# A change to a kernel

A Trainium2 kernel in Tile. Each change is traced through the code before it is run; then its result is given, and at the end why.

## The inputs

From the reference program:

~~~python
D_MODEL = 1024
BATCH = 1
SEQ = 512
DEPTH = 1
CONV_WIDTH = 512
CONV_K = 31
HGRN_HEADS = 4
HGRN_DK = 128
HGRN_DV = 128
HGRN_KW = HGRN_HEADS * HGRN_DK
HGRN_VW = HGRN_HEADS * HGRN_DV
CHUNK = 64
MEM_LEN = 256
XA_HEADS = 4
XA_HEAD_DIM = D_MODEL // XA_HEADS
N_GROUPS = 4
EXPERTS_PER_GROUP = 8
N_EXPERTS = N_GROUPS * EXPERTS_PER_GROUP
TOP_K = 2
D_FF = 512
EPS = 1e-6
ROUTER_BIAS_SCALE = 0.01
_COLS = (CONV_WIDTH, CONV_WIDTH, HGRN_KW, HGRN_KW, HGRN_VW, HGRN_VW, D_MODEL, D_MODEL)
IN_COLS = sum(_COLS)
SPLITS = [sum(_COLS[:i]) for i in range(1, len(_COLS))]
kernel_name = 'hybrid_conv_hgrn2_xattn_hmoe_layer'
_drawn_inputs = setup_inputs
def setup_inputs(seed: int = 0) -> dict:
    key = jax.random.key(seed)
    ks = iter(jax.random.split(key, 32))
    def nrm(shape, fan_in):
        return jax.random.normal(next(ks), shape, jnp.float32) * (fan_in ** -0.5)
    def gain(shape):
        return 1.0 + 0.02 * jax.random.normal(next(ks), shape, jnp.float32)
    def small(shape, scale):
        return scale * jax.random.normal(next(ks), shape, jnp.float32)
    L = DEPTH
    return {
        'x': jax.random.normal(next(ks), (BATCH, SEQ, D_MODEL), jnp.float32),
        'mem': jax.random.normal(next(ks), (BATCH, MEM_LEN, D_MODEL), jnp.float32),
        'norm_mix_g': gain((L, D_MODEL)),
        'w_in': nrm((L, D_MODEL, IN_COLS), D_MODEL),
        'conv_w': nrm((L, CONV_K, CONV_WIDTH), CONV_K),
        'conv_b': small((L, CONV_WIDTH), 0.02),
        'conv_ln_g': gain((L, CONV_WIDTH)),
        'conv_ln_b': small((L, CONV_WIDTH), 0.02),
        'conv_w_out': nrm((L, CONV_WIDTH, D_MODEL), CONV_WIDTH),
        'hgrn_lb_logits': small((L + 1, HGRN_KW), 0.5),
        'hgrn_onorm_g': gain((L, HGRN_DV)),
        'hgrn_w_out': nrm((L, HGRN_VW, D_MODEL), HGRN_VW),
        'w_mix_out': nrm((L, D_MODEL, D_MODEL), D_MODEL),
        'norm_xa_g': gain((L, D_MODEL)),
        'norm_mem_g': gain((L, D_MODEL)),
        'xa_w_q': nrm((L, D_MODEL, D_MODEL), D_MODEL),
        'xa_w_k': nrm((L, D_MODEL, D_MODEL), D_MODEL),
        'xa_w_v': nrm((L, D_MODEL, D_MODEL), D_MODEL),
        'xa_w_o': nrm((L, D_MODEL, D_MODEL), D_MODEL),
        'norm_ffn_g': gain((L, D_MODEL)),
        'router_group_w': nrm((L, D_MODEL, N_GROUPS), D_MODEL),
        'router_group_b': small((L, N_GROUPS), ROUTER_BIAS_SCALE),
        'router_expert_w': nrm((L, D_MODEL, N_EXPERTS), D_MODEL),
        'router_expert_b': small((L, N_EXPERTS), ROUTER_BIAS_SCALE),
        'moe_w_gate': nrm((L, N_EXPERTS, D_MODEL, D_FF), D_MODEL),
        'moe_w_up': nrm((L, N_EXPERTS, D_MODEL, D_FF), D_MODEL),
        'moe_w_down': nrm((L, N_EXPERTS, D_FF, D_MODEL), D_FF),
        'final_norm_g': gain((D_MODEL,)),
    }
def setup_inputs(seed=0):
    import zlib
    import numpy as np
    out = dict(_drawn_inputs(seed))
    spreads = {}
    factors = {'norm_mix_g': 3.029,
     'conv_b': 2.827,
     'conv_ln_g': 12.345,
     'conv_ln_b': 14.28,
     'hgrn_onorm_g': 5.244,
     'norm_xa_g': 8.0,
     'norm_mem_g': 4.897,
     'router_group_b': 44.264,
     'router_expert_b': 38.504,
     'final_norm_g': 9.73,
     'norm_ffn_g': 8.0}
    for name, (base, spread) in spreads.items():
        noise = np.random.default_rng([zlib.crc32(name.encode()), seed]).standard_normal(out[name].shape)
        drawn = base * np.exp(spread * noise) if base else spread * noise
        out[name] = jnp.asarray(drawn.astype(out[name].dtype))
    for name, factor in factors.items():
        out[name] = (out[name] * factor).astype(out[name].dtype)
    return out
~~~

## The kernel

This version passes the check below. Parts that the changes do not touch are left out, as marked.

~~~python
from contextlib import ExitStack
import numpy as np
import concourse.bacc as bacc
import concourse.bass as bass
import concourse.tile as tile
from concourse import bass_utils, mybir
from concourse._compat import with_exitstack
from concourse.bass import ds
F32 = mybir.dt.float32
F32R = mybir.dt.float32r
BF16 = mybir.dt.bfloat16
I32 = mybir.dt.int32
U8 = mybir.dt.uint8
AF = mybir.ActivationFunctionType
OP = mybir.AluOpType
AX = mybir.AxisListType
PSUM = bass.MemoryType.PSUM
SP, ACT, DVE = mybir.EngineType.SP, mybir.EngineType.Activation, mybir.EngineType.DVE
EPS = 1e-6
BIG = 1e30
T = 512
D = 1024
NB = 4
CW = 512
NH = 4
TAPS = 31
MEM = 256
NE = 32
FF = 512
LEVELS = (64, 32, 16, 8, 4, 2, 1)
NST = 4
HEAVY = 4
MIDS = 10
NTL = 16
SLACK = 3000
LA = 16
class Meter:
    def __init__(self, engine, cost):
        self.engine, self.cost, self.clock = engine, cost, 0.0
    def __getattr__(self, name):
        f = getattr(self.engine, name)
        def call(*args, **kw):
            out = args[0] if args else kw["out"]
            self.clock += self.cost(out, kw)
            return f(*args, **kw)
        return call
def free_size(ap):
    return int(np.prod(ap.shape[1:]))
def dve_cost(out, kw):
    return 160 + 1.05 * free_size(out)
def act_cost(out, kw):
    return 200 + 0.72 * free_size(out)
def no_cost(out, kw):
    return 0
def pe_cost(out, kw):
    n = free_size(out)
    if kw.get("lhsT") is not None and kw["lhsT"].dtype == F32R:
        return 0.42 * n if n >= 256 else 213
    return 1.68 * n if kw.get("lhsT") is not None else 110
@with_exitstack
def tile_layer(ctx, tc, x, mem, norm_mix_g, w_in, conv_w, conv_b, conv_ln_g, conv_ln_b, conv_w_out,
# ... lines 62 to 68 left out
    V, S, G, PE = meters
    def dump(name, ap):
        if dbg and name in dbg:
            nc.sync.dma_start(out=dbg[name], in_=ap)
# ... lines 73 to 77 left out
    const = ctx.enter_context(tc.tile_pool(name="const", bufs=1))
    keep = ctx.enter_context(tc.tile_pool(name="keep", bufs=1))
    pool = ctx.enter_context(tc.tile_pool(name="pool", bufs=3))
    psum = ctx.enter_context(tc.tile_pool(name="psum", bufs=8, space=PSUM))
    ctx.enter_context(tc.manual_schedule())
    def unit(name, dt=F32):
        return pool.tile([128, 2048], dt, name=name, tag="u", bufs=16)
    def side(name):
        return pool.tile([128, 1024], F32, name=name, tag="x", bufs=2)
    def q4(name, dt=F32, tag="o"):
        return pool.tile([128, 1024], dt, name=name, tag=tag, bufs=4 if tag == "o" else 3)
    def bank(name):
        return psum.tile([128, 512], F32, name=name, tag="b")
    plan = []
    def plan_t(w, c0, ncols, nk):
        for c in range(c0, c0 + ncols, 256):
            for k in range(0, nk, 4):
                plan.append((w, k, 4, c, 256))
    def plan_n(w, c0, ncols):
        for c in range(c0, c0 + ncols, 512):
            for k in range(0, 8, 2):
                plan.append((w, k, 2, c, 512))
    raws, splits, used = [], [], [0]
    RAW, SPL, WIDE = 4, 3, 16
    extra = []
    def push_raw():
# ... lines 104 to 116 left out
        raw = pool.tile([128, 1024], F32, name="raw", tag="raw", bufs=2)
# ... lines 118 to 120 left out
    def push_split(lo_eng=None):
        i = len(splits)
        while len(raws) <= i:
            push_raw()
        nk = plan[i][2]
        hi, lo = q4("wh", F32R, "wh"), q4("wl", F32R, "wl")
        raw = raws[i][:, i % 2 * 1024:][:, :1024] if i < WIDE else raws[i]
        S.copy(out=hi, in_=raw)
        (lo_eng or (V if i < WIDE and i % 2 else G)).tensor_tensor(out=lo, in0=raw, in1=hi.bitcast(F32), op=OP.subtract)
        splits.append(tuple(t.rearrange("p (k c) -> p k c", k=nk) for t in (hi, lo)))
    def ahead(i, spl=SPL):
        while len(splits) < min(i + spl, len(plan)):
            push_split()
        while len(raws) < min(i + (RAW if i >= WIDE else RAW + 2), len(plan)):
            push_raw()
        if extra:
            extra.pop(0)()
    def chunk(spl=SPL):
        i = used[0]
        used[0] += 1
        ahead(i, spl)
        return splits[i]
    threads = []
    done = set()
    def now():
        return max(m.clock for m in meters[:2])
    def pump():
        t0 = meters[3].clock
        for m in meters[:2]:
            m.clock = max(m.clock, t0)
        for t in list(threads):
            while meters[0].clock < meters[3].clock + SLACK and t[1] <= meters[3].clock:
                if not step(t):
                    break
    def step(t):
        try:
            t[1] = next(t[0]) or 0
        except StopIteration:
            threads.remove(t)
            return False
        return t[1] >= 0
    def drain(t=None):
        while threads if t is None else t in threads:
            step(t or threads[0])
    def start_thread(gen):
        t = [gen, 0]
        threads.append(t)
        return t
    def until(name):
        while name not in done:
            yield -1
    def mm3(ps, a, b, start, stop):
        if len(b[0].shape) == 3:
            ps = ps.rearrange("p (b t) -> p b t", t=128)
        PE.matmul(ps, lhsT=a[0], rhs=b[0], start=start, stop=False)
        PE.matmul(ps, lhsT=a[0], rhs=b[1], start=False, stop=False)
        PE.matmul(ps, lhsT=a[1], rhs=b[0], start=False, stop=stop)
    def gemm_t(ncols, nk, act, n, evac, parts=1, mid=None):
        for c in range(0, ncols, 256):
# ... lines 180 to 194 left out
            if parts > 1:
                m = n // parts
                for q in range(parts):
# ... lines 198 to 204 left out
                    if mid and q < parts - 1:
                        mid()
    def gemm_n(act, blocks, evac, stagger=False, mid=None, after={}):
        pss = [bank("pn") for _ in range(blocks)]
        def part(j, w, b):
            for kk in range(2):
                k = 2 * j + kk
                mm3(pss[b], [t[:, b * 128:(b + 1) * 128] for t in act(k)], [t[:, kk, :] for t in w],
                    k == 0, k == 7)
# ... lines 214 to 249 left out
    xs = keep.tile([128, NB, D], F32, name="xs")
# ... lines 251 to 255 left out
    for _ in range(2):
# ... lines 257 to 260 left out
        extra.append(lambda b=b: nc.sync.dma_start(out=xs[:, b, :], in_=x[b * 128:(b + 1) * 128, :]))
# ... lines 262 to 264 left out
    def carve(n, dt=F32):
        a = ca[:, cat[0]:cat[0] + n]
        cat[0] += n
        assert cat[0] <= 1024
        return a
# ... lines 270 to 274 left out
    ident = const.tile([128, 128], F32, name="ident")
    G.affine_select(ident, ones, pattern=[[1, 128]], compare_op=OP.is_equal, fill=0.0, base=0,
                    channel_multiplier=-1)
    identr = const.tile([128, 128], F32R, name="identr")
    V.tensor_copy(out=identr, in_=ident)
    onesr = const.tile([128, 128], F32R, name="onesr")
    V.tensor_copy(out=onesr, in_=ones)
    st = const.tile([128, 96], F32, name="st")
    def rsqrt_steps(v, y, t):
        V.tensor_scalar(y.bitcast(I32), v.bitcast(I32), 1, None, op0=OP.arith_shift_right)
        yield
        V.tensor_scalar(y.bitcast(I32), y.bitcast(I32), -1.0, float(0x5F3759DF), op0=OP.mult, op1=OP.add)
        yield
        for _ in range(3):
            V.scalar_tensor_tensor(t, y, -0.5, v, op0=OP.mult, op1=OP.mult)
            yield
            V.tensor_tensor(out=t, in0=t, in1=y, op=OP.mult)
            yield
            V.scalar_tensor_tensor(y, t, 1.5, y, op0=OP.add, op1=OP.mult)
            yield
    def rsqrt(ssq, y, t, n):
        V.tensor_scalar(ssq, ssq, 1.0 / n, EPS, op0=OP.mult, op1=OP.add)
        for _ in rsqrt_steps(ssq, y, t):
            pass
# ... lines 299 to 317 left out
    def act_pair(name, dt=F32R):
        hi = [unit(name + "h", dt) for _ in range(2)]
        lo = [unit(name + "l", dt) for _ in range(2)]
        hv, lv = ([t.rearrange("p (k t) -> p k t", k=4) for t in s] for s in (hi, lo))
        return hv, lv
    def taker(pair):
        return lambda k: (pair[0][k // 4][:, k % 4, :], pair[1][k // 4][:, k % 4, :])
    def transposed(src, k0, dst_h, dst_l):
        ps = bank("px")
        for k in range(4):
            PE.transpose(ps[:, k * 128:(k + 1) * 128], src[:, (k0 + k) * 128:(k0 + k + 1) * 128], ident)
        pv = ps.rearrange("p (k t) -> p k t", k=4)
        S.copy(out=dst_h, in_=pv)
        V.tensor_tensor(out=dst_l, in0=pv, in1=dst_h.bitcast(F32), op=OP.subtract)
    memT = [unit("memT", F32R).rearrange("p (k t) -> p k t", k=8) for _ in range(2)]
    gmem = tmp[:, 1152:1160]
    pg = bank("pg")
# ... lines 335 to 352 left out
    def act_m(k):
        return memT[0][:, k, :], memT[1][:, k, :]
    vec_at, at, small = {}, 0, []
# ... lines 356 to 365 left out
    def vec(name, i, n=1):
        return vecs[:, vec_at[name] + i:vec_at[name] + i + n]
# ... lines 368 to 373 left out
    trib = const.tile([128, 128], BF16, name="trib")
    onesb = const.tile([128, 128], BF16, name="onesb")
    it1 = const.tile([128, 128], F32, name="it1")
    dn = const.tile([128, 4], F32, name="dn")
    e_row = const.tile([128, 32], F32, name="e_row")
    e_col = const.tile([128, 1], I32, name="e_col")
    kc = const.tile([64, 8], F32, name="kc")
    R2 = const.tile([64, 64], F32, name="R2")
    base = const.tile([64, 32], F32, name="base")
    wr = const.tile([128, 8, 36], F32, name="wr")
    br = const.tile([128, 36], F32, name="br")
    gfn = const.tile([128, 8], F32, name="gfn")
    Mb = const.tile([128, 4, 32], BF16, name="Mb")
    ids = const.tile([1, 32], I32, name="ids")
    cnts = const.tile([1, 32], F32, name="cnts")
    PCo = const.tile([128, 4, 64], F32, name="PCo")
    tli = const.tile([1, 2 * NTL + 1], I32, name="tli")
# ... lines 391 to 466 left out
    def ev_key(i, ps):
        if i == 0:
            first_key.append(ps)
            return
        if i == 1:
            pr = bank("pr")
            PE.matmul(pr[:, :256], lhsT=ones, rhs=diag, start=True, stop=True)
            V.tensor_copy(out=rmem, in_=pr[:, :256])
            V.tensor_tensor(out=keyT[:, 0, :], in0=first_key[0], in1=rmem, op=OP.mult)
        V.tensor_tensor(out=keyT[:, i, :], in0=ps, in1=rmem, op=OP.mult)
    def ev_val(b, ps):
        S.activation(valN[:, b, c * 512:(c + 1) * 512], ps, AF.Copy, scale=st[:, 66 + b:67 + b])
# ... lines 479 to 482 left out
    def u4(name, dt=F32):
        return unit(name, dt).rearrange("p (c t) -> p c t", c=4)
# ... lines 485 to 488 left out
    def ev_f(i, ps):
        S.activation(cum[:, i, :], ps, AF.Tanh, scale=0.5)
        V.tensor_scalar(kT[:, i, :], cum[:, i, :], fa[:, 4 + i:5 + i], fa[:, i:i + 1], op0=OP.mult, op1=OP.add)
        V.tensor_scalar(cum[:, i, :], cum[:, i, :], fa[:, i:i + 1], fa[:, 8 + i:9 + i], op0=OP.mult, op1=OP.add)
    gemm_t(512, 8, act_h, T, ev_f)
    def ev_silu2(dst, name):
        def ev(i, ps):
            S.activation(dst[:, i, :], ps, AF.Tanh, scale=0.5)
            V.scalar_tensor_tensor(dst[:, i, :], dst[:, i, :], 1.0, ps, op0=OP.add, op1=OP.mult)
            if i == 3:
                done.add(name)
        return ev
    state = {}
    ohl = []
    def hgrn_state():
        ST, qe, ke, elast = (state[n] for n in ("ST", "qe", "ke", "elast"))
        hs = q4("hs")[:, :512].rearrange("p (h v) -> p h v", h=4)
        oN = u4("oN")
        ssq, y, t = st[:, 16:32], st[:, 32:48], st[:, 48:64]
        sq = q4("sq")
        for b in range(NB):
            po = bank("po")
# ... lines 511 to 516 left out
            if b < NB - 1:
                pk = bank("pk")
                for h in range(NH):
                    PE.transpose(pk[:, h * 128:(h + 1) * 128], ke[:, h, b * 128:(b + 1) * 128], ident)
                kn = q4("kn")[:, :512]
                S.copy(out=kn, in_=pk)
                yield now()
# ... lines 524 to 527 left out
                if b == 0:
                    V.tensor_copy(out=hs, in_=pst.rearrange("p (h v) -> p h v", h=4))
                else:
                    for h in range(NH):
                        V.scalar_tensor_tensor(hs[:, h, :], hs[:, h, :], elast[:, h * 4 + b:h * 4 + b + 1],
# ... lines 533 to 552 left out
            V.scalar_tensor_tensor(gT[:, h, :], ps, vec("on", 0), gT[:, h, :], op0=OP.mult, op1=OP.mult)
# ... lines 554 to 557 left out
    def hgrn_scores():
# ... lines 559 to 563 left out
        ST = u4("ST")
        state["ST"] = ST
        G.memset(ST, 0.0)
        def scores(li, left, right, at):
            for b in range(NB):
# ... lines 569 to 573 left out
                if li == 7:
                    V.copy_predicated(ST[:, b, :].rearrange("p (h t) -> p h t", h=4),
                                      masks[:, li:li + 1, :].to_broadcast([128, 4, 128]),
                                      ps.rearrange("p (h t) -> p h t", h=4))
                else:
                    m = LEVELS[li]
                    to, mask, sc = (t.rearrange("p (n two m) -> p n two m", two=2, m=m)[:, :, 1, :]
# ... lines 581 to 586 left out
        for li, m in enumerate(LEVELS):
# ... lines 588 to 594 left out
            if prev is None:
                yield from until("q")
            else:
                yield from scores(li - 1, prev, prev, at)
            V.tensor_tensor(out=zv[:, :, 0, :], in0=zv[:, :, 0, :], in1=kv[:, :, 0, :], op=OP.mult)
# ... lines 600 to 607 left out
        elast = const.tile([128, 16], F32, name="elast")
# ... lines 609 to 624 left out
    def col_sum(pair, name):
        ps = bank(name)
        for c in range(4):
            for j in range(2):
                PE.matmul(ps, lhsT=onesr, rhs=pair[j][:, c, :], start=c + j == 0, stop=c == 3 and j == 1)
        return ps
    def conv():
        cv = u4("cv")
        chl.extend((u4("ch", F32R), u4("cl", F32R)))
        def split_col(src, c):
            S.copy(out=chl[0][:, c, :], in_=src[:, c, :])
            V.tensor_tensor(out=chl[1][:, c, :], in0=src[:, c, :], in1=chl[0][:, c, :].bitcast(F32), op=OP.subtract)
# ... lines 637 to 652 left out
        pmu = col_sum(chl, "pmu")
        mu = q4("mu")[:, :512]
        S.activation(mu, pmu, AF.Copy, scale=1.0 / CW)
        sq = u4("sq")
# ... lines 657 to 664 left out
        pvar = col_sum(chl, "pvar")
        ln = q4("ln")
        y, t = ln[:, :512], ln[:, 512:]
        v = mu
# ... lines 669 to 674 left out
        for _ in range(3):
# ... lines 676 to 693 left out
        def ev_cg(i, ps):
            S.activation(uT[:, 2 * c + i, :], ps, AF.Tanh, scale=0.5)
        def ev_ca(i, ps):
            V.scalar_tensor_tensor(uT[:, 2 * c + i, :], uT[:, 2 * c + i, :], 1.0, ps, op0=OP.add, op1=OP.mult)
            done.add(("u", 2 * c + i))
# ... lines 699 to 706 left out
    def ev_gate(i, ps):
        w, i = i // 8, i % 8
        if i % 4 == 0:
            gates[w][i // 4] = u4("gate")
        S.activation(gates[w][i // 4][:, i % 4, :], ps, AF.Tanh, scale=0.5)
    gemm_t(2 * D, 8, act_h, T, ev_gate)
    drain(t_sc)
    def ev_rec(i, ps):
        t = gates[1][i // 4][:, i % 4, :]
        V.scalar_tensor_tensor(t, t, 1.0, ps, op0=OP.add, op1=OP.mult)
# ... lines 717 to 719 left out
    def ev_conv(i, ps):
        t0, t1 = (gates[w][i // 4][:, i % 4, :] for w in range(2))
        V.scalar_tensor_tensor(t0, t0, 1.0, ps, op0=OP.add, op1=OP.mult)
        V.tensor_tensor(out=t0, in0=t0, in1=t1, op=OP.add)
        h, l = (mT[j][i // 4][:, i % 4, :] for j in range(2))
        S.copy(out=h, in_=t0)
        G.tensor_tensor(out=l, in0=t0, in1=h.bitcast(F32), op=OP.subtract)
    gemm_t(D, 4, lambda k: (chl[0][:, k, :], chl[1][:, k, :]), T, ev_conv)
    gxa = q4("gxa")
    nc.sync.dma_start(out=gxa, in_=norm_xa_g.to_broadcast([128, D]))
    h2T = [[unit("h2", F32R).rearrange("p (b k t) -> p b k t", b=4, k=4) for _ in range(2)] for _ in range(2)]
    def resid(b, c, ps, half, col):
        t = xs[:, b, c * 512:(c + 1) * 512]
        V.scalar_tensor_tensor(t, ps, half, t, op0=OP.mult, op1=OP.add)
        sq = q4("sq")
        S.activation(sq[:, :512], t, AF.Square, accum_out=st[:, col + 4 * c + b:col + 4 * c + b + 1])
    xg = [unit("xg").rearrange("p (b d) -> p b d", b=NB) for _ in range(2)]
    def gained(b, c, eng):
        eng.tensor_tensor(out=xg[c][:, b, :], in0=xs[:, b, c * 512:(c + 1) * 512], in1=gxa[:, c * 512:(c + 1) * 512],
                          op=OP.mult)
    def h2_piece(b, c):
        transposed(xg[c][:, b, :], 0, h2T[0][c][:, b], h2T[1][c][:, b])
    def h2_first():
        for b in range(NB):
            gained(b, 0, G)
        yield now() + 5000
        for b in range(NB):
            h2_piece(b, 0)
            yield now()
    gemm_n(taker(mT), NB, lambda b, ps: resid(b, 0, ps, 0.5, 64))
    start_thread(h2_first())
    def ev_mix(b, ps):
        resid(b, 1, ps, 0.5, 64)
        gained(b, 1, V)
        if b:
            h2_piece(b - 1, 1)
    KV = {}
    def split_kv(h):
        t = unit("kv", F32R).rearrange("p (i two m) -> p i two m", i=4, two=2)
        for i, src in ((0, keyT[:, h * 2:h * 2 + 2, :]), (2, valN[:, :, h * 256:(h + 1) * 256])):
            S.copy(out=t[:, i], in_=src)
            V.tensor_tensor(out=t[:, i + 1], in0=src, in1=t[:, i].bitcast(F32), op=OP.subtract)
        KV[h] = t
# ... lines 763 to 767 left out
    def rest_of_h2():
        h2_piece(3, 1)
        V.tensor_tensor(out=st[:, 64:68], in0=st[:, 64:68], in1=st[:, 68:72], op=OP.add)
        rsqrt(st[:, 64:68], rq, st[:, 72:76], D)
        V.tensor_scalar(nrq, rq, -1.0 / 16.0, None, op0=OP.mult)
        V.tensor_scalar(rq, rq, 1.0 / 16.0, None, op0=OP.mult)
    mx, sm = st[:, 0:16], st[:, 16:32]
    oT = act_pair("oT")
    def act_q(k):
        return [h2T[i][k // 4][:, :, k % 4, :] for i in range(2)]
    PT = {}
    def scores(h, q2):
        Ps = q4("P").rearrange("p (b m) -> p b m", b=4)
        for b2 in range(2):
            ps = bank("psc")
# ... lines 783 to 799 left out
    def probs_t(h, Ps):
        PT[h] = unit("PT", F32R).rearrange("p (i c t) -> p i c t", i=2, c=2)
        for mc in range(2):
            ps = bank("ppt")
            for b in range(NB):
                PE.transpose(ps[:, b * 128:(b + 1) * 128], Ps[:, b, mc * 128:(mc + 1) * 128], ident)
            S.copy(out=PT[h][:, 0, mc, :], in_=ps)
            V.tensor_tensor(out=PT[h][:, 1, mc, :], in0=ps, in1=PT[h][:, 0, mc, :].bitcast(F32), op=OP.subtract)
    def pv_out(h):
        for k in range(2):
            i = h * 2 + k
            ps = bank("pot")
            for mc in range(2):
                mm3(ps, [KV[h][:, 2 + j, mc, k * 128:(k + 1) * 128] for j in range(2)],
                    [PT[h][:, j, mc, :] for j in range(2)], mc == 0, mc == 1)
            hi, lo = (oT[j][i // 4][:, i % 4, :] for j in range(2))
            S.copy(out=hi, in_=ps)
            V.tensor_tensor(out=lo, in0=ps, in1=hi.bitcast(F32), op=OP.subtract)
    Ps = {}
    for h in range(NH):
        q2 = [q4("q2", F32R).rearrange("p (k t) -> p k t", k=2) for _ in range(2)]
        def ev_q(i, ps):
            S.copy(out=q2[0][:, i, :], in_=ps)
            V.tensor_tensor(out=q2[1][:, i, :], in0=ps, in1=q2[0][:, i, :].bitcast(F32), op=OP.subtract)
        if h:
            gemm_t(256, 8, act_q, T, ev_q)
        else:
            gemm_t(256, 8, act_q, T, ev_q, parts=2, mid=rest_of_h2)
        if h > 0:
            probs_t(h - 1, Ps[h - 1])
        Ps[h] = scores(h, q2)
        if h < NH - 1:
            split_kv(h + 1)
        if h > 0:
            pv_out(h - 1)
    eviews = [w.rearrange("e (p k) c -> e p (k c)", k=k) for w, k in ((moe_w_gate, 8), (moe_w_up, 8), (moe_w_down, 4))]
    heavy = [[(NE - 1 - i, 32), (NST + i, 96)] for i in range(HEAVY)]
    mids = [*range(2, NST), *range(NST + HEAVY, NST + HEAVY + MIDS)]
    light = list(range(NST + HEAVY + MIDS, NE - HEAVY))
    triple = [[(mids[i], 64), (light[2 * i], 32), (light[2 * i + 1], 32)] for i in range(len(light) // 2)]
    rest = [(o, 64) for o in mids[len(triple):]]
    rest = [rest[i:i + 2] for i in range(0, len(rest), 2)]
    t, h, r = (iter(v) for v in (triple, heavy, rest[::-1]))
    blocks = [[(0, 64), (1, 64)]] + [next({"t": t, "h": h, "r": r}[c]) for c in "tthrhtrhtrhrt"]
    assert sorted(o for blk in blocks for o, cap in blk) == list(range(NE))
    nblk = len(blocks)
    def segments(p):
        res, s0 = [], 0
        for j, (o, cap) in enumerate(blocks[p]):
            off = 0
            while off < cap:
                n = 32 if s0 % 64 or cap - off < 64 else 64
                res.append((s0, n, j, off))
                s0, off = s0 + n, off + n
        return res
    def slots(p):
        return sum(cap for o, cap in blocks[p])
    eidx = [None] * NE
    loaded = {}
    def load_unit(src, i, name):
        u = unit(name)
        n = 2048 if nload[0] < 6 * NE - 1 else 1024
        for c in range(0, 2048, n):
            nc.sync.dma_start(out=u[:, c:c + n], in_=src[:, i * 2048 + c:i * 2048 + c + n])
        return u
    def load_halves(src, i, name):
        ts = []
        for h in range(2):
            tag = HALVES[nload[0]][h]
            ts.append(pool.tile([128, 1024], F32, name=name, tag=tag, bufs={"o": 4, "x": 2, "raw": 2}.get(tag, 3)))
            c = i * 2048 + h * 1024
            nc.sync.dma_start(out=ts[h], in_=src[:, c:c + 1024])
        return ts
    def rows_of(u, kk, n):
        if isinstance(u, list):
            u, kk, n = u[kk // (n // 2)], kk % (n // 2), n // 2
        return u.rearrange("p (k c) -> p k c", k=n)[:, kk, :]
    def expert_src(which, o):
        e = o if o < NST else eidx[o]
        v = eviews[which]
        return v[e] if isinstance(e, int) else v[ds(e, 1)].rearrange("e p c -> p (e c)")
    def loader():
        for p, blk in enumerate(blocks):
            for w in range(3):
                loaded[p, w] = [[] for _ in blk]
        for p, blk in enumerate(blocks):
            order = [(p, w, i, j) for w in range(3) for i in range(2) for j in range(len(blk))]
            if p == 0:
                late = order.pop()
            if p == 1:
                g0, g1, u0, u1, d0, d1 = order[0::3]
                order = [*EARLY[:2], d0, late, g0, d1, EARLY[2], g1, u0, u1, EARLY[3], *order[1::3], *order[2::3]]
            for q, w, i, j in order:
                if p > 1 and (q, w, i, j) in EARLY:
                    continue
                o = blocks[q][j][0]
                if o >= NST and eidx[o] is None:
                    eidx[o] = nc.values_load(ids[0:1, o:o + 1], engines=[SP], min_val=0, max_val=NE - 1)
                load = load_halves if nload[0] in HALVES else load_unit
                loaded[q, w][j].append(load(expert_src(w, o), i, "w" + "gud"[w]))
                yield
    EARLY = [(2, w, i, 0) for w in range(2) for i in range(2)]
    loads, nload, HALVES = loader(), [0], {
        14: ("wh", "wl"), 15: ("x", "raw"), 18: ("wh", "wl"), 19: ("wh", "wl"), 20: ("o", "o")}
    def load_ahead(n):
        while nload[0] < min(n, 6 * NE):
            next(loads)
            nload[0] += 1
    hb0 = unit("hb").rearrange("p (k t) -> p k t", k=4)
    G.memset(hb0[:, 0, 0:1], 0.0)
    for i in range(2, 12, 2):
        extra.append(lambda i=i: load_ahead(i))
    gemm_n(taker(oT), NB, lambda b, ps: resid(b, 0, ps, 1.0, 32),
           after={0: lambda: probs_t(3, Ps[3]), 1: lambda: pv_out(3)})
    plT, pl = bank("plT"), bank("pl")
    rtmp = q4("rtmp")
    rat = [0]
    def rt(*shape):
        n = int(np.prod(shape))
        a = rtmp[:, rat[0]:rat[0] + n]
        rat[0] += n
        assert rat[0] <= 1024
        if len(shape) == 2:
            a = a.rearrange("p (a b) -> p a b", a=shape[0])
        return a
    lg = rt(4, 36)
    hb1 = {}
    def x2_t(b, half):
        ps = bank("px")
        for k in range(4):
            PE.transpose(ps[:, k * 128:(k + 1) * 128], xs[:, b, (half * 4 + k) * 128:(half * 4 + k + 1) * 128], ident)
        return ps
    def half0():
        for b in range(NB):
            ps = x2_t(b, 0)
            V.tensor_copy(out=hb0[:, :, b * 128:(b + 1) * 128], in_=ps.rearrange("p (k t) -> p k t", k=4))
            yield now()
        for k in range(4):
            PE.matmul(plT[:36, :], lhsT=wr[:, k, :], rhs=hb0[:, k, :], start=k == 0, stop=False, skip_group_check=True)
    def turned(b):
        ps = x2_t(b, 1)
        hb1[b] = q4("hb1")
        S.copy(out=hb1[b][:, 0:512], in_=ps)
    def logits(b):
        sl = slice(b * 128, (b + 1) * 128)
        for k in range(4):
            PE.matmul(plT[:36, sl], lhsT=wr[:, 4 + k, :], rhs=hb1[b][:, k * 128:(k + 1) * 128], start=False,
                      stop=k == 3, skip_group_check=True)
        S.copy(out=hb1[b][:36, 512:640], in_=plT[:36, sl])
    def logits_back(b):
        PE.transpose(pl[:, b * 36:(b + 1) * 36], hb1[b][:36, 512:640], ident[:36, :36])
    def factor(b):
        v, y, t, p = (st[:, c + b:c + b + 1] for c in (32, 36, 40, 44))
        V.scalar_tensor_tensor(v, y, 1.0 / D, v, op0=OP.mult, op1=OP.add)
        yield
        yield from rsqrt_col(v, y, t, p)
# ... lines 956 to 959 left out
    PC = rt(4, 64)
    def route(b):
        def col(t):
            return t[:, b:b + 1]
# ... lines 964 to 988 left out
    def go_on(gens, n=99):
        for _ in range(n):
            for g in gens:
                next(g, None)
    def ev_o(b, ps):
        if b == 0:
            V.tensor_scalar(st[:, 32:36], st[:, 32:36], 1.0 / D, EPS, op0=OP.mult, op1=OP.add)
        if b == 3:
            go_on(ch[0:1], 1)
        if b:
            logits(b - 1)
        resid(b, 1, ps, 1.0, 32)
        if b == 1:
            go_on(ch[0:2], 10)
        if b == 2:
            go_on(ch[0:1], 4)
    def mid_o(b):
        if b == 0:
            drain()
        else:
            turned(b - 1)
        if b > 1:
            logits_back(b - 2)
            go_on(ch[0:1] if b == 2 else ch[1:3], 6)
    ppos = bank("ppos")
    def positions(b):
        for b2 in range(b + 1):
            PE.matmul(ppos[:, b * 32:(b + 1) * 32], lhsT=trib if b2 == b else onesb, rhs=Mb[:, b2, :],
                      start=b2 == 0, stop=b2 == b)
        yield
        V.tensor_tensor(out=PC[:, b, 0:32], in0=ppos[:, b * 32:(b + 1) * 32], in1=Mb[:, b], op=OP.mult)
        yield
    OHB = pool.tile([128, 1024], F32, name="OH", tag="raw", bufs=2).rearrange("p (i b s) -> p i b s", i=2, b=4)
    def one_hot(p, pc):
        OH = OHt[p] = OHB[:, p % 2]
        s0 = 0
        for o, n in blocks[p]:
            V.tensor_tensor(out=OH[:, :, s0:s0 + n], in0=it1[:, None, :n].to_broadcast([128, 4, n]),
                            in1=pc[:, :, o:o + 1].to_broadcast([128, 4, n]), op=OP.is_equal)
            s0 += n
        if s0 < 128:
            V.memset(OH[:, :, s0:], 0.0)
    def xt_rows(XT, ps, k):
        V.tensor_tensor(out=XT[:, k:k + 4, :], in0=ps.rearrange("p (k s) -> p k s", k=4),
                        in1=gfn[:, k:k + 4, None].to_broadcast([128, 4, 128]), op=OP.mult)
    def xt_tile():
        return side("XT").rearrange("p (k s) -> p k s", k=8)
    def gather(OH):
        XT = xt_tile()
        for k in range(8):
            if k % 4 == 0:
                ps = bank("pd")
            sl = slice(k % 4 * 128, k % 4 * 128 + 128)
            for b in range(NB):
                PE.matmul(ps[:, sl], lhsT=xs[:, b, k::8], rhs=OH[:, b, :],
                          start=b == 0, stop=b == NB - 1)
            if k % 4 == 3:
                xt_rows(XT, ps, k - 3)
        return XT
    OHt, XTt = {0: OHB[:, 0]}, {0: xt_tile()}
    g0 = [bank("pd") for _ in range(2)]
    def gather0(b):
        V.tensor_tensor(out=OHt[0][:, b].rearrange("p (j s) -> p j s", j=2),
                        in0=it1[:, None, :64].to_broadcast([128, 2, 64]),
                        in1=PC[:, b, 0:2, None].to_broadcast([128, 2, 64]), op=OP.is_equal)
        yield
        for k in range(8):
            PE.matmul(g0[k // 4][:, k % 4 * 128:k % 4 * 128 + 128], lhsT=xs[:, b, k::8],
                      rhs=OHt[0][:, b, :], start=b == 0 and k % 4 == 0, stop=b == NB - 1, skip_group_check=True)
            if b == NB - 1 and k % 4 == 3:
                xt_rows(XTt[0], g0[k // 4], k - 3)
            if k == 3:
                yield
    def chain(b):
        yield from factor(b)
        yield from route(b)
        yield from positions(b)
        yield from gather0(b)
# ... lines 1067 to 1091 left out
    if upto < 2:
        for b in range(NB):
            nc.sync.dma_start(out=out[b * 128:(b + 1) * 128, :], in_=xs[:, b, :])
        return
    for b in range(NB):
# ... lines 1097 to 1101 left out
    def order():
        rw = rt(2, 32)
        krow, krk = rw[:64, 0, :], rw[:64, 1, :]
        V.scalar_tensor_tensor(krow, ppos[:64, 128:160], 32.0, base, op0=OP.mult, op1=OP.add)
        V.scalar_tensor_tensor(kc[:, 1:2], pcnt[:64, :1], 32.0, kc[:, 2:3], op0=OP.mult, op1=OP.add)
        V.tensor_scalar(krk, krow, kc[:, 1:2], 0.0, op0=OP.is_gt, op1=OP.add, accum_out=kc[:, 4:5])
        for j in range(2):
            sl = slice(j * 32, (j + 1) * 32)
            V.tensor_scalar(R2[sl, sl], e_row[sl, :], kc[sl, 4:5], None, op0=OP.is_equal)
        V.tensor_copy(out=kc[:, 5:6], in_=pcnt[:64, :1])
# ... lines 1112 to 1125 left out
    def ordered_ids():
        pid = bank("pid")
        PE.matmul(pid[0:1, 0:32], lhsT=kc[0:32, 0:1], rhs=R2[0:32, 0:32], start=True, stop=True)
        PE.matmul(pid[0:1, 32:64], lhsT=kc[0:32, 5:6], rhs=R2[0:32, 0:32], start=True, stop=True)
        V.tensor_copy(out=ids, in_=pid[0:1, 0:32])
        V.tensor_copy(out=cnts, in_=pid[0:1, 32:64])
    def ordered():
        pct = bank("pct")
        for b in range(NB):
            PE.transpose(pct[:64, b * 128:(b + 1) * 128], PC[:, b, :], ident)
        pcs = q4("pcs")
        S.copy(out=pcs[:64, :512], in_=pct[:64, :])
        ppc = bank("ppc")
        for b in range(NB):
            PE.matmul(ppc[:, b * 64:(b + 1) * 64], lhsT=pcs[:64, b * 128:(b + 1) * 128], rhs=R2, start=True, stop=True)
        V.tensor_copy(out=PCo, in_=ppc[:, :256].rearrange("p (b e) -> p b e", b=4))
    def past_caps():
        t = q4("ext")[0:1, :]
        nx = t[:, 0:128].rearrange("p (a b) -> p a b", a=4)
        capr, crow, nex, endx = (t[:, 128 + 32 * i:160 + 32 * i] for i in range(4))
        V.memset(capr, 64.0)
        V.memset(capr[:, NST:NST + HEAVY], 96.0)
        V.memset(capr[:, NST + HEAVY + MIDS:], 32.0)
        V.tensor_tensor(out=crow, in0=cnts, in1=capr, op=OP.subtract)
        for i in range(4):
# ... lines 1151 to 1173 left out
    accs = [pool.tile([128, 1024], F32, name="acc", tag=tag, bufs=bufs)
            for tag, bufs in (("wh", 3), ("wl", 3), ("raw", 2), ("o", 4))]
    begun = []
    Y, OHT, WS, RS = {}, {}, {}, {}
    def acc(b):
        return accs[b]
    def turned_oh(OH):
        ps = bank("pst")
        for b in range(NB):
            PE.transpose(ps[:, b * 128:(b + 1) * 128], OH[:, b, :], ident)
        oht = q4("oht", F32R)[:, :512]
        S.copy(out=oht, in_=ps)
        return oht
    def token_cols(p, n):
        wc = pool.tile([128, 16], F32, name="wc", tag="wc", bufs=2).rearrange("p (b j) -> p b j", b=4)
        for j in range(n):
            o = blocks[p][j][0]
            V.tensor_copy(out=wc[:, :, j:j + 1], in_=PCo[:, :, 32 + o:33 + o])
        V.tensor_copy(out=wc[:, :, n:n + 1], in_=st[:, 36:40, None])
        return wc
    def slot_cols(p, n, wc=None):
        OH = OHt[p]
        if wc is None:
            wc = token_cols(p, n)
        pw = bank("pw")
        for s0 in range(0, slots(p), 64):
            for b in range(NB):
                PE.matmul(pw[s0:s0 + 64, 0:n + 1], lhsT=OH[:, b, s0:s0 + 64], rhs=wc[:, b, 0:n + 1],
                          start=b == 0, stop=b == NB - 1)
        wsl = pool.tile([128, 8], F32, name="wsl", tag="wsl", bufs=6)
        V.tensor_copy(out=wsl[:slots(p), 1:2], in_=pw[:slots(p), n:n + 1])
        RS[p] = wsl[:, 1:2]
        if n:
            for s0, m, j, off in segments(p):
                V.tensor_copy(out=wsl[s0:s0 + m, 0:1], in_=pw[s0:s0 + m, j:j + 1])
            WS[p] = wsl[:, 0:1]
    def proj(p, which, mid=None):
        ws = loaded[p, which]
        XT = XTt[p]
        ps = bank("pg")
        order = [(k, sg) for k in range(8) for sg in segments(p)]
        if p < 2:
            order.sort(key=lambda u: (u[0] // 4, p and -u[1][0], u[1]))
        for i, (k, (s0, n, j, off)) in enumerate(order):
            w = rows_of(ws[j][k // 4], k % 4, 4)
            PE.matmul(ps[s0:s0 + n, :], lhsT=XT[:, k, s0:s0 + n], rhs=w, start=k == 0, stop=k == 7)
            if mid and i == 5:
                mid()
        return ps
    def hidden(sg, hd, n=128):
        ph = bank("ph")
        for k in range(4):
            PE.transpose(ph[:, k * n:(k + 1) * n], sg[:n, k::4], ident[:n, :n])
        S.copy(out=hd[:, :4 * n], in_=ph[:, :4 * n])
    def weighted(pys, wsl, n=128):
        yh, yl = q4("yh", F32R, "wh"), q4("yl", F32R, "wl")
        for hf in range(2):
            sl = slice(hf * 512, (hf + 1) * 512)
            S.activation(yh[:n, sl], pys[hf][:n], AF.Copy, scale=wsl[:n])
            V.scalar_tensor_tensor(yl[:n, sl], pys[hf][:n], wsl[:n], yh[:n, sl].bitcast(F32),
                                   op0=OP.mult, op1=OP.subtract)
        return yh[:n], yl[:n]
    def down(p, hd):
        nw = slots(p)
        ws = loaded[p, 2]
        pys = [bank("py") for _ in range(2)]
        segs = segments(p)
        order = [(k, hf, sg) for k in range(4) for hf in range(2) for sg in segs]
        if p == nblk - 1:
            order = [u for sg in segs for u in order if u[0] < 2 and u[2] == sg] + \
                [u for u in order if u[0] > 1 and u[2] == segs[0]] + [u for u in order if u[0] > 1 and u[2] != segs[0]]
        for k, hf, (s0, n, j, off) in order:
            w = rows_of(ws[j][k // 2], k % 2, 2)[:, hf * 512:(hf + 1) * 512]
            PE.matmul(pys[hf][s0:s0 + n, :], lhsT=hd[:, k * nw + s0:k * nw + s0 + n], rhs=w, start=k == 0, stop=k == 3)
        return weighted(pys, WS[p], nw)
    def combine(oht, y, after=None):
        for b in range(NB):
            for hf in range(2):
                ps = bank("pc")
                sl = slice(hf * 512, (hf + 1) * 512)
                for i in range(2):
                    PE.matmul(ps, lhsT=oht[:y[i].shape[0], b * 128:(b + 1) * 128], rhs=y[i][:, sl], start=i == 0, stop=i == 1)
                V.tensor_tensor(out=acc(b)[:, sl], in0=ps, in1=acc(b)[:, sl] if begun else xs[:, b, sl], op=OP.add)
                if after:
                    after(b, hf)
        begun.append(1)
    def past(ntile):
        with tc.For_i(0, ntile, 1) as j:
            past_block(j)
    def past_block(j):
        oj = nc.values_load(tli[0:1, ds(j, 1)], engines=[SP, DVE], min_val=0, max_val=NE - 1)
        bj = nc.values_load(tli[0:1, ds(j + NTL, 1)], engines=[DVE], min_val=0, max_val=T)
        ej = nc.values_load(ids[0:1, ds(oj, 1)], engines=[SP], min_val=0, max_val=NE - 1)
        it6 = side("it6")
        G.iota(it6[:, :640], pattern=[[1, 640]], base=1, channel_multiplier=0, allow_small_or_imprecise_dtypes=True)
        pj = pool.tile([128, 16], F32, name="pj", tag="wc", bufs=2)
        pjw = pj[:, 4:12].rearrange("p (b j) -> p b j", j=2)
        V.tensor_copy(out=pj[:, 0:4, None], in_=PCo[:, :, ds(oj, 1)])
        V.tensor_copy(out=pjw[:, :, 0:1], in_=PCo[:, :, ds(oj + 32, 1)])
        V.tensor_copy(out=pjw[:, :, 1:2], in_=st[:, 36:40, None])
        OH = pool.tile([128, 1024], F32, name="OH", tag="raw", bufs=2)[:, :512].rearrange("p (b s) -> p b s", b=4)
        V.tensor_tensor(out=OH, in0=it6[:, ds(bj, 128)][:, None, :].to_broadcast([128, 4, 128]),
                        in1=pj[:, 0:4, None].to_broadcast([128, 4, 128]), op=OP.is_equal)
        XT = gather(OH)
        oht = turned_oh(OH)
        pw = bank("pw")
        for b in range(NB):
            PE.matmul(pw[:, :2], lhsT=OH[:, b, :], rhs=pjw[:, b, :], start=b == 0, stop=b == NB - 1)
        wsl = pool.tile([128, 8], F32, name="wsl", tag="wsl", bufs=6)
        V.tensor_copy(out=wsl[:, 0:2], in_=pw[:, :2])
        ws = [[load_unit(v[ds(ej, 1)].rearrange("e p c -> p (e c)"), i, "w") for i in range(2)] for v in eviews]
        def proj1(which):
            ps = bank("pg")
            for k in range(8):
                w = ws[which][k // 4].rearrange("p (k c) -> p k c", k=4)[:, k % 4, :]
                PE.matmul(ps, lhsT=XT[:, k, :], rhs=w, start=k == 0, stop=k == 7)
            return ps
        t = q4("sghd")
        sg, hd = t[:, :512], t[:, 512:]
        S.activation(sg, proj1(0), AF.Silu, scale=wsl[:, 1:2])
        V.scalar_tensor_tensor(sg, proj1(1), wsl[:, 1:2], sg, op0=OP.mult, op1=OP.mult)
        hidden(sg, hd)
        pys = []
        for hf in range(2):
            ps = bank("py")
            for k in range(4):
                w = ws[2][k // 2].rearrange("p (k c) -> p k c", k=2)[:, k % 2, hf * 512:(hf + 1) * 512]
                PE.matmul(ps, lhsT=hd[:, k * 128:(k + 1) * 128], rhs=w, start=k == 0, stop=k == 3)
            pys.append(ps)
        combine(oht, weighted(pys, wsl[:, 0:1]))
    def gain_rows(row):
        gfin = unit("gfin")[:, :D]
        for hf in range(2):
            ps = bank("pgf")
            PE.matmul(ps, lhsT=ident[0:1, 0:1].to_broadcast([1, 128]), rhs=row[:, hf * 512:(hf + 1) * 512],
                      start=True, stop=True)
            S.copy(out=gfin[:, hf * 512:(hf + 1) * 512], in_=ps)
        return gfin
    def known():
        ordered_ids()
        slot_cols(0, 0)
        combine_weights()
        load_ahead(28)
    order()
    for p in range(nblk):
        if p == nblk - 1:
            grow = q4("grow", tag="wl")[0:1, :]
            nc.scalar.dma_start(out=grow, in_=final_norm_g[None, :])
            ntile = nc.values_load(tli[0:1, 2 * NTL:2 * NTL + 1], min_val=0, max_val=NTL)
        if p:
            load_ahead(6 * sum(len(blk) for blk in blocks[:p + 1]) + 16)
        if p and p + 1 < nblk:
            one_hot(p + 1, PCo)
            wc = token_cols(p + 1, len(blocks[p + 1]))
        t = q4("sghd")
        sg, hd = t[:, :512], t[:, 512:]
        n = slots(p)
        pg = proj(p, 0, None if p else known)
        S.activation(sg[:n], pg[:n], AF.Silu, scale=RS[p][:n])
        if p and p + 1 < nblk:
            slot_cols(p + 1, len(blocks[p + 1]), wc)
        if p > 1:
            combine(OHT[p - 1], Y[p - 1])
        if p == nblk - 1:
            OHT[p] = turned_oh(OHt[p])
            gfin = gain_rows(grow)
        pu = proj(p, 1)
        V.scalar_tensor_tensor(sg[:n], pu[:n], RS[p][:n], sg[:n], op0=OP.mult, op1=OP.mult)
        if p == 1:
            combine(OHT[0], Y[0])
        if p:
            if 1 < p < nblk - 1:
                XTt[p + 1] = gather(OHt[p + 1])
            hidden(sg, hd, n)
            if p < nblk - 1:
                OHT[p] = turned_oh(OHt[p])
            Y[p] = down(p, hd)
            if p == 1:
                XTt[2] = gather(OHt[2])
            if p == 3:
                past_caps()
        else:
            ordered()
            hidden(sg, hd, n)
            one_hot(p + 1, PCo)
            OHT[p] = turned_oh(OHt[p])
            slot_cols(p, len(blocks[p]))
            wc = token_cols(p + 1, len(blocks[p + 1]))
            Y[p] = down(p, hd)
            slot_cols(p + 1, len(blocks[p + 1]), wc)
            XTt[p + 1] = gather(OHt[p + 1])
    past(ntile)
    res = [unit("res").rearrange("p (b d) -> p b d", b=2) for _ in range(2)]
    def norm2(b):
        v, t1, y, t = (st[:, c + b:c + b + 2] for c in (0, 4, 8, 12))
        V.scalar_tensor_tensor(v, t1, 1.0, v, op0=OP.mult, op1=OP.add)
        yield
        V.tensor_scalar(v, v, 1.0 / D, EPS, op0=OP.mult, op1=OP.add)
        yield
        yield from rsqrt_steps(v, y, t)
    fin = [norm2(0), norm2(2)]
    def store(b):
        rb, a = res[b // 2][:, b % 2, :], st[:, 8 + b:9 + b]
        if b == 3:
            V.scalar_tensor_tensor(rb, acc(b), a, gfin, op0=OP.mult, op1=OP.mult)
        elif b == 1:
            V.tensor_scalar(rb, rb, a, None, op0=OP.mult)
        else:
            S.activation(rb, rb, AF.Copy, scale=a)
        nc.sync.dma_start(out=out[b * 128:(b + 1) * 128, :], in_=rb)
    def last(b, hf):
        sl = slice(hf * 512, (hf + 1) * 512)
        t = q4("sq", tag="wl")
        S.activation(t[:, :512], acc(b)[:, sl], AF.Square, accum_out=st[:, 4 * hf + b:4 * hf + b + 1])
        if b < 3:
            G.tensor_tensor(out=res[b // 2][:, b % 2, sl], in0=acc(b)[:, sl], in1=gfin[:, sl], op=OP.mult)
        if b * 2 + hf >= 5:
            go_on(fin[0:1], 2 if b == 2 else 1)
    combine(OHT[nblk - 1], Y[nblk - 1], last)
    go_on(fin[0:1], 5)
    go_on(fin, 12)
# ... lines 1395 to 1399 left out
INPUTS = ("x", "mem", "norm_mix_g", "w_in", "conv_w", "conv_b", "conv_ln_g", "conv_ln_b", "conv_w_out",
# ... lines 1401 to 1403 left out
def kernel(**inputs):
    nc = bacc.Bacc("TRN2", target_bir_lowering=False, num_devices=1)
    arrays, aps = {}, []
    for name in INPUTS:
        a = np.ascontiguousarray(inputs[name])
        arrays[f"in_{name}_dram"] = a
        aps.append(nc.dram_tensor(f"in_{name}_dram", a.shape, mybir.dt.from_np(a.dtype), kind="ExternalInput").ap())
    o = nc.dram_tensor("out_0_dram", (1, T, D), F32, kind="ExternalOutput").ap()
    with tile.TileContext(nc) as tc:
        tile_layer(tc, *aps, o)
    r = bass_utils.run_bass_kernel_spmd(nc, [arrays], core_ids=[0])
    return r.results[0]["out_0_dram"]
~~~

## The check

Each version is built for the chip and then run in the instruction-level simulator with its race detector on. The run must end, and the outputs must be finite and agree with the reference within bounds. A version can fail by a data race, a semaphore race, a deadlock, NaN or inf, wrong values, a read of memory that it has not written, or a refusal by the build. The simulator fills memory that was never written with NaN and refuses most reads of bytes that still belong to an earlier tile. Tile gives a tile its slot at its first write; tiles of one tag take their slots in the order in which the code first writes them, while other ready work may be reordered; a deadlock over slots is found when the kernel is built.

## Change 1, to the kernel above

~~~diff
--- before.py
+++ after.py
@@ -840,7 +840,7 @@
     rest = [(o, 64) for o in mids[len(triple):]]
     rest = [rest[i:i + 2] for i in range(0, len(rest), 2)]
     t, h, r = (iter(v) for v in (triple, heavy, rest[::-1]))
-    blocks = [[(0, 64), (1, 64)]] + [next({"t": t, "h": h, "r": r}[c]) for c in "tthrhtrhtrhrt"]
+    blocks = [[(0, 64), (1, 64)]] + [next({"t": t, "h": h, "r": r}[c]) for c in "tthrthrhtrhrt"]
     assert sorted(o for blk in blocks for o, cap in blk) == list(range(NE))
     nblk = len(blocks)
     def segments(p):
@@ -874,8 +874,7 @@
         if isinstance(u, list):
             u, kk, n = u[kk // (n // 2)], kk % (n // 2), n // 2
         return u.rearrange("p (k c) -> p k c", k=n)[:, kk, :]
-    def expert_src(which, o):
-        e = o if o < NST else eidx[o]
+    def expert_src(which, e):
         v = eviews[which]
         return v[e] if isinstance(e, int) else v[ds(e, 1)].rearrange("e p c -> p (e c)")
     def loader():
@@ -896,7 +895,7 @@
                 if o >= NST and eidx[o] is None:
                     eidx[o] = nc.values_load(ids[0:1, o:o + 1], engines=[SP], min_val=0, max_val=NE - 1)
                 load = load_halves if nload[0] in HALVES else load_unit
-                loaded[q, w][j].append(load(expert_src(w, o), i, "w" + "gud"[w]))
+                loaded[q, w][j].append(load(expert_src(w, o if o < NST else eidx[o]), i, "w" + "gud"[w]))
                 yield
     EARLY = [(2, w, i, 0) for w in range(2) for i in range(2)]
     loads, nload, HALVES = loader(), [0], {
@@ -1264,14 +1263,14 @@
         oj = nc.values_load(tli[0:1, ds(j, 1)], engines=[SP, DVE], min_val=0, max_val=NE - 1)
         bj = nc.values_load(tli[0:1, ds(j + NTL, 1)], engines=[DVE], min_val=0, max_val=T)
         ej = nc.values_load(ids[0:1, ds(oj, 1)], engines=[SP], min_val=0, max_val=NE - 1)
-        it6 = side("it6")
+        it6 = q4("it6", tag="wh")
         G.iota(it6[:, :640], pattern=[[1, 640]], base=1, channel_multiplier=0, allow_small_or_imprecise_dtypes=True)
         pj = pool.tile([128, 16], F32, name="pj", tag="wc", bufs=2)
         pjw = pj[:, 4:12].rearrange("p (b j) -> p b j", j=2)
         V.tensor_copy(out=pj[:, 0:4, None], in_=PCo[:, :, ds(oj, 1)])
         V.tensor_copy(out=pjw[:, :, 0:1], in_=PCo[:, :, ds(oj + 32, 1)])
         V.tensor_copy(out=pjw[:, :, 1:2], in_=st[:, 36:40, None])
-        OH = pool.tile([128, 1024], F32, name="OH", tag="raw", bufs=2)[:, :512].rearrange("p (b s) -> p b s", b=4)
+        OH = OHB[:, nblk % 2]
         V.tensor_tensor(out=OH, in0=it6[:, ds(bj, 128)][:, None, :].to_broadcast([128, 4, 128]),
                         in1=pj[:, 0:4, None].to_broadcast([128, 4, 128]), op=OP.is_equal)
         XT = gather(OH)
@@ -1281,25 +1280,27 @@
             PE.matmul(pw[:, :2], lhsT=OH[:, b, :], rhs=pjw[:, b, :], start=b == 0, stop=b == NB - 1)
         wsl = pool.tile([128, 8], F32, name="wsl", tag="wsl", bufs=6)
         V.tensor_copy(out=wsl[:, 0:2], in_=pw[:, :2])
-        ws = [[load_unit(v[ds(ej, 1)].rearrange("e p c -> p (e c)"), i, "w") for i in range(2)] for v in eviews]
+        wt = [unit("w") for _ in range(4)]
+        def weights(which):
+            ws = wt[which % 2 * 2:][:2]
+            for i in range(2):
+                nc.sync.dma_start(out=ws[i], in_=expert_src(which, ej)[:, i * 2048:(i + 1) * 2048])
+            return ws
         def proj1(which):
-            ps = bank("pg")
+            ps, ws = bank("pg"), weights(which)
             for k in range(8):
-                w = ws[which][k // 4].rearrange("p (k c) -> p k c", k=4)[:, k % 4, :]
-                PE.matmul(ps, lhsT=XT[:, k, :], rhs=w, start=k == 0, stop=k == 7)
+                PE.matmul(ps, lhsT=XT[:, k, :], rhs=rows_of(ws[k // 4], k % 4, 4), start=k == 0, stop=k == 7)
             return ps
         t = q4("sghd")
         sg, hd = t[:, :512], t[:, 512:]
         S.activation(sg, proj1(0), AF.Silu, scale=wsl[:, 1:2])
         V.scalar_tensor_tensor(sg, proj1(1), wsl[:, 1:2], sg, op0=OP.mult, op1=OP.mult)
         hidden(sg, hd)
-        pys = []
-        for hf in range(2):
-            ps = bank("py")
-            for k in range(4):
-                w = ws[2][k // 2].rearrange("p (k c) -> p k c", k=2)[:, k % 2, hf * 512:(hf + 1) * 512]
-                PE.matmul(ps, lhsT=hd[:, k * 128:(k + 1) * 128], rhs=w, start=k == 0, stop=k == 3)
-            pys.append(ps)
+        pys, ws = [bank("py") for _ in range(2)], weights(2)
+        for k in range(4):
+            for hf in range(2):
+                PE.matmul(pys[hf], lhsT=hd[:, k * 128:(k + 1) * 128],
+                          rhs=rows_of(ws[k // 2], k % 2, 2)[:, hf * 512:(hf + 1) * 512], start=k == 0, stop=k == 3)
         combine(oht, weighted(pys, wsl[:, 0:1]))
     def gain_rows(row):
         gfin = unit("gfin")[:, :D]
@@ -1335,6 +1336,7 @@
         if p > 1:
             combine(OHT[p - 1], Y[p - 1])
         if p == nblk - 1:
+            past(ntile)
             OHT[p] = turned_oh(OHt[p])
             gfin = gain_rows(grow)
         pu = proj(p, 1)
@@ -1362,7 +1364,6 @@
             Y[p] = down(p, hd)
             slot_cols(p + 1, len(blocks[p + 1]), wc)
             XTt[p + 1] = gather(OHt[p + 1])
-    past(ntile)
     res = [unit("res").rearrange("p (b d) -> p b d", b=2) for _ in range(2)]
     def norm2(b):
         v, t1, y, t = (st[:, c + b:c + b + 2] for c in (0, 4, 8, 12))
~~~

### Trace

1. The hunks, in order.
 - `blocks`: the block string goes from `tthrhtrhtrhrt` to `tthrthrhtrhrt`. This alters the block order, hence load order and slot shapes.
 - `expert_src(which, e)` takes the expert itself, and `loader` passes `o if o < NST else eidx[o]`.
 - `past_block`: `it6` moves from tag "x" to tag "wh", and `OH` becomes `OHB[:, nblk % 2]` instead of a new "raw" tile.
 - `past_block`: six weight units become four, `wt`, filled by `weights(which)`. The down product runs k outside and hf inside, over two banks.
 - Main loop: `past(ntile)` moves from after the loop into the last block, between `combine(OHT[p - 1], Y[p - 1])` and `turned_oh(OHt[p])`.

2. Block string. `mids` has 2 + 10 = 12 entries and `light` has 10 (18 to 27), giving 5 triples. `rest` has 7 entries, so 4 groups, reversed with the single first. The new string has five t, four h and four r, so no `next` runs dry and the sorted assertion holds. `nblk` = 14. Lengths are 2,3,3,2,1,3,2,2,2,3,2,2,2,3, sum 32. Only blocks 5 and 6 change places; block 2, which `EARLY` names, is still a triple, and the last is still t with 128 slots.

3. Does the swap starve the "u" ring of 16? `load_ahead(6 * sum(...) + 16)` asks at most 16 tiles past block p. For the blocks that swap, load i in effect needs a slot of load i-16 or earlier, which belongs to block p or before, and the products of block p need none of the later loads. For p = 4 the sum is 11, so the target is 82. Block 5 now holds loads 66 to 83; its last two are issued at p = 5 and wait only for block 4 and early block 5 readers. No cycle. Segments for t are (0,64),(64,32),(96,32), a shape already used by block 1.

4. `expert_src`: for `o < NST` an int reaches `v[e]`; otherwise the register value takes the `ds(e, 1)` branch. `eidx[o]` is filled two lines above the call. In the loop `ej` takes the `ds` branch and gives [128, 4096], cut at `i * 2048`, matching a [128, 2048] unit. Source bytes are unchanged.

5. `OH = OHB[:, nblk % 2]`: 14 % 2 = 0. `OHB` is viewed as (i=2, b=4, s=128), so the slice is [128, 4, 128], the shape needed. The moved loop runs while block 13's one-hot is live; that is `OHB[:, 13 % 2]`, index 1. Index 0 held block 12, whose readers are `gather(OHt[12])`, `slot_cols(12)` (both in trip 11) and `turned_oh(OHt[12])` in trip 12, all traced before. A write after those reads is a dependency that Tile tracks. The "raw" tag holds `OHB` and one `acc`, exactly 2, and asks for no third.

6. Does the loop, now in mid-block, overfill a ring? Live tiles at p = 13 inside `past_block`:
 - "u", 16 slots. Block 13 loads 18 tiles: 6 gate, 6 up, 6 down. `load_ahead(min(n, 192))` at the head of trip 13 issues all. `proj(13, 0)` is traced before the loop, so the gate six are released by its readers, and the last two down loads fit then. Up and down hold 12; `wt` needs 4; 12 + 4 = 16. `hb0` had its last printed use in the router; `gfin` and `res` are first written after the loop. It fits exactly.
 - "x", 2 slots: `XTt[13]`, still needed by `proj(p, 1)`, and the loop's `XT`. `it6` would have been the third, and it has left this tag.
 - "wh", 3 slots: `acc`, `it6`, `yh`. `Y[12]` was last read by `combine(OHT[12], Y[12])`, which stands above the call.
 - "wl", 3 slots: `acc`, `grow` (read later by `gain_rows`), `yl`.
 - "o", 4 slots: `acc`, block 13's `sghd`, the loop's `oht`, the loop's `sghd`. `OHT[12]` is released; `OHT[13]` is made after the loop.
 - "wc" 2 and "wsl" 6: one of each in the loop, beside block 13's `wsl`, which `RS` and `WS` keep.
 Every ring closes, several with nothing spare.

7. PSUM, 8 banks: block 13's `pg` is consumed by the Silu before the loop. Inside, at most two `pys` are held beside short-lived ones; both are read by `weighted` before `combine` asks for `pc`. Interleaving hf puts the two accumulation groups in two different banks. The Trainium skill's PSUM page says that `first_mm` clears bits of its own bank only, so `start=k == 0` for one does not disturb the other.

8. `weights`: which = 0 fills `wt[0:2]`, 1 fills `wt[2:4]`, 2 fills `wt[0:2]` again. Could the down weights land over gate rows still being read? The DMA writes the same tile that the gate matmuls read, so Tile orders write after read. PE does not need the down data until after both projections, and SP waits only on earlier PE work: no cycle. The next trip's `weights(0)` follows the back-edge barrier. `rows_of(ws[k // 4], k % 4, 4)` gives [128, 512] and `rows_of(ws[k // 2], k % 2, 2)` gives [128, 1024] cut by hf: the same views as before.

9. `it6` as `q4("it6", tag="wh")` is [128, 1024] F32. Columns 0:640 are written; the read `ds(bj, 128)` with `bj` up to 512 ends at 640. Iota on GpSimd into SBUF is legal.

10. Are values that the loop reads ready earlier? `tli` comes from `past_caps` at p = 3 (its body partly left out), `ids` and `PCo` from block 0, `st[:, 36:40]` from the router. `ntile` is loaded at the head of trip 13. `begun` is non-empty since p = 1, so `combine` adds into written `acc`. `norm2` and `last` write `st` columns 0 to 15 only after the loop. With zero trips, nothing after the loop depends on a tile of it.

11. What spans the loop? Up and down loads, the `grow` DMA, `sg`, `XTt[13]` and `RS[13]` are written before and read after. Could SP be stuck at loop entry on loads 190 and 191? They need gate slots, whose PE readers stand before the loop on PE, so SP gets through. Ordering in-flight DMAs against the semaphore reset is Tile's own bookkeeping; the printed lines give nothing that escapes it.

12. Values: overflow contributions join `acc` before block 13's, as they did before the change. `turned_oh(OHt[13])` reads half 1, which the loop does not touch.

13. Weighing: no fault was found. The riskiest access is the fourth `wt` unit in a ring holding twelve live weights; it is closed by `proj(p, 0, ...)` standing before `past(ntile)`. Next is `OH` beside the live one-hot, closed by `nblk % 2` differing from 13 % 2. The remaining doubt is the loop with loads pending across it. The forecast is a pass.

Verdict before the run: it passes the check (chance of passing: 83 in 100).

### Result

The version passed the check.

## Why change 1 passed

A near version deadlocked:

~~~text
DeadlockException: Deadlock detected!
Tile it6_7587 (needed by I-7544, BassTileLoopBlock from kernel.py::1261) is waiting for a slot of tag 'u' of pool 'pool' (bufs=16); only 12 of that tag's slots are held (by wd_7291, wd_7293, wd_7295, wd_7297, wd_7480, wd_7482, wu_7279, wu_7281, wu_7283, wu_7285, wu_7287, wu_7289), but this control-flow block can't start until as many are free as its body uses.
If the tiles on a line above must be live at the same time, raise bufs= for their tag or give some of them another tag.
  line 1410, in kernel: with tile.TileContext(nc) as tc:
~~~

From that version to this one:

~~~diff
--- before.py
+++ after.py
@@ -875,6 +875,5 @@
             u, kk, n = u[kk // (n // 2)], kk % (n // 2), n // 2
         return u.rearrange("p (k c) -> p k c", k=n)[:, kk, :]
-    def expert_src(which, o):
-        e = o if o < NST else eidx[o]
+    def expert_src(which, e):
         v = eviews[which]
         return v[e] if isinstance(e, int) else v[ds(e, 1)].rearrange("e p c -> p (e c)")
@@ -897,5 +896,5 @@
                     eidx[o] = nc.values_load(ids[0:1, o:o + 1], engines=[SP], min_val=0, max_val=NE - 1)
                 load = load_halves if nload[0] in HALVES else load_unit
-                loaded[q, w][j].append(load(expert_src(w, o), i, "w" + "gud"[w]))
+                loaded[q, w][j].append(load(expert_src(w, o if o < NST else eidx[o]), i, "w" + "gud"[w]))
                 yield
     EARLY = [(2, w, i, 0) for w in range(2) for i in range(2)]
@@ -1265,5 +1264,5 @@
         bj = nc.values_load(tli[0:1, ds(j + NTL, 1)], engines=[DVE], min_val=0, max_val=T)
         ej = nc.values_load(ids[0:1, ds(oj, 1)], engines=[SP], min_val=0, max_val=NE - 1)
-        it6 = unit("it6")
+        it6 = q4("it6", tag="wh")
         G.iota(it6[:, :640], pattern=[[1, 640]], base=1, channel_multiplier=0, allow_small_or_imprecise_dtypes=True)
         pj = pool.tile([128, 16], F32, name="pj", tag="wc", bufs=2)
@@ -1282,6 +1281,10 @@
         wsl = pool.tile([128, 8], F32, name="wsl", tag="wsl", bufs=6)
         V.tensor_copy(out=wsl[:, 0:2], in_=pw[:, :2])
+        wt = [unit("w") for _ in range(4)]
         def weights(which):
-            return [load_unit(eviews[which][ds(ej, 1)].rearrange("e p c -> p (e c)"), i, "w") for i in range(2)]
+            ws = wt[which % 2 * 2:][:2]
+            for i in range(2):
+                nc.sync.dma_start(out=ws[i], in_=expert_src(which, ej)[:, i * 2048:(i + 1) * 2048])
+            return ws
         def proj1(which):
             ps, ws = bank("pg"), weights(which)
~~~

The tight place is tag "u", 16 slots, at the point where `past(ntile)` now stands. Block 13 has three experts, so six up and six down units are loaded but read only by `proj(p, 1)` and `down`, traced after the loop. Twelve slots stay held. `pg = proj(p, 0, ...)` precedes the loop, so the six gate units are free by then.

The near version shows the limit. Its message lists exactly those twelve (six `wd_`, six `wu_`) and states the deciding rule: the block "can't start until as many are free as its body uses". Four were free. That body took `it6 = unit("it6")` plus two `load_unit` tiles in each of three `weights` calls, seven "u" tiles in all. The held units' readers stand after the loop, and under `tc.manual_schedule()`, which keeps the written order, neither side can move.

In the passing version `wt = [unit("w") for _ in range(4)]` is the body's only demand on "u", with `weights(2)` refilling `wt[0:2]`, and `it6` sits in "wh" beside one `acc` and `yh`, three of three. 12 + 4 = 16. Whether the builder counts the near body as seven tiles or a smaller peak is not pinned, and either edit alone is not run. In the kernel before the change the loop followed the last block, whose units no longer had readers to come.

On a chip. No chip run of this version is shown, and a pass in the simulator leaves that open.

The trace in hindsight. The forecast was right. Step 6 decided it: twelve held weights plus four `wt` units, and `it6` fitting "wh". The message confirms its twelve by name, the late pair `wd_7480` and `wd_7482` matching its last two down loads. The pass settles step 11's doubt, loads and tiles pending across the loop, for the check only. Step 10's `tli` rested on the partly omitted `past_caps`, and step 6's "last printed use" of `hb0` on printed lines only.

To carry over. When a Tile loop is moved between a block's loads and their later readers, count per tag the slots held across it, and require the free remainder to cover the slots that the loop body uses beyond those its own tiles already hold, since the builder will not start the loop on fewer.
